# A change to a kernel

A Trainium2 kernel in raw Bass. Each change is traced through the code before it is run; then its result is given, and at the end why.

## The inputs

From the reference program:

~~~python
D_MODEL = 2048
BATCH = 1
SEQ = 256
DEPTH = 1
Q_BLOCK = 128
ROPE_THETA = 10000.0
NORM_EPS = 1e-6
MLA_HEADS = 8
MLA_NOPE_DIM = 128
MLA_ROPE_DIM = 64
MLA_V_DIM = 128
MLA_Q_LORA = 512
MLA_KV_LORA = 256
MLA_OUT = MLA_HEADS * MLA_V_DIM
DIFF_HEADS = 4
DIFF_HEAD_DIM = 128
DIFF_V_DIM = 2 * DIFF_HEAD_DIM
DIFF_W = DIFF_HEADS * 2 * DIFF_HEAD_DIM
DIFF_OUT = DIFF_HEADS * DIFF_V_DIM
MIX_WIDTH = MLA_OUT + DIFF_OUT
IN_SPLITS = (MLA_Q_LORA, MLA_KV_LORA, MLA_ROPE_DIM, DIFF_W, DIFF_W, DIFF_W)
IN_WIDTH = sum(IN_SPLITS)
MEM_TOKENS = 256
X_HEADS = 4
X_HEAD_DIM = 128
X_WIDTH = X_HEADS * X_HEAD_DIM
FFN_HIDDEN = int(math.ceil(8 * D_MODEL / 3 / 256) * 256)
PLE_DIM = 256
HEAD_DIM = 128
ATTN_HEADS = 8
RET_HEADS = 8
ATTN_WIDTH = ATTN_HEADS * HEAD_DIM
RET_WIDTH = RET_HEADS * HEAD_DIM
MIX_WIDTH_2 = ATTN_WIDTH + RET_WIDTH
IN_COLS = 3 * ATTN_WIDTH + 4 * RET_WIDTH
D_FF = -(-(8 * D_MODEL) // (3 * 256)) * 256
MOBA_BLOCK = 256
MOBA_TOPK = 3
MOBA_Q_CHUNK = 32
def setup_inputs(seed=0):
    out = dict(first_inputs(seed))
    for name, value in second_inputs(seed + 1).items():
        if name != "x":
            out[name + "_2"] = value
    return out
def setup_inputs(seed=0):
    import zlib
    import numpy as np
    out = dict(_drawn_inputs(seed))
    spreads = {}
    factors = {'g_q_lat': 8.0,
     'g_kv_lat': 8.0,
     'g_diff_sub': 3.783,
     'g_xattn': 8.0,
     'g_mem': 8.0,
     'g_ffn': 3.384,
     'q_norm_2': 8.0,
     'k_norm_2': 8.0,
     'g_ret_2': 2.997,
     'g_ple_2': 22.25,
     'b_ple_gate_2': 200.0}
    for name, (base, spread) in spreads.items():
        noise = np.random.default_rng([zlib.crc32(name.encode()), seed]).standard_normal(out[name].shape)
        drawn = base * np.exp(spread * noise) if base else spread * noise
        out[name] = __import__('jax').numpy.asarray(drawn.astype(out[name].dtype))
    for name, factor in factors.items():
        out[name] = (out[name] * factor).astype(out[name].dtype)
    return out
~~~

## The kernel

This version passes the check below. Parts that the changes do not touch are left out, as marked.

~~~python
from contextlib import ExitStack, contextmanager
import numpy as np
import concourse.bass as bass
from concourse import mybir
F32 = mybir.dt.float32
F32R = mybir.dt.float32r
I32 = mybir.dt.int32
ALU = mybir.AluOpType
ACT = mybir.ActivationFunctionType
AX = mybir.AxisListType
P = 128
T = 256
TT = T // P
D = 2048
KC = D // P
CB = 4
NB = CB * P
UK = 2
UE = UK * NB
RING = 4
MLA_H, NOPE, ROPE, Q_LAT, KV_LAT = 8, 128, 64, 512, 256
# ... lines 22 to 32 left out
BCOLS = CB * T
NBD = D // NB
# ... lines 35 to 67 left out
    def add(self, n=1):
        self.fixed += n
        return self.value()
# ... lines 71 to 109 left out
def two_blocks(nc: bass.Bass, stream, mem_in, mem_tok, x_in, x_tok, p_in, decay_in, vectors, rows_in,
               head_rows, consts, tables, positions, out):
    with ExitStack() as ctx:
        def sb(name, shape, dt=F32):
            return ctx.enter_context(nc.sbuf_tensor(name, shape, dt))
        def sem(name):
            return ctx.enter_context(nc.semaphore(name))
# ... lines 117 to 120 left out
        norm_hi = sb("norm_hi", [P, KC * T], F32R)
        norm_lo = sb("norm_lo", [P, KC * T], F32R)
        mix_hi = sb("mix_hi", [P, KC * T], F32R)
        mix_lo = sb("mix_lo", [P, KC * T], F32R)
        heads = sb("heads", [P, 14 * BCOLS])
        tmp_a = sb("tmp_a", [P, BCOLS])
        tmp_b = sb("tmp_b", [P, BCOLS])
        tmp_c = sb("tmp_c", [P, BCOLS])
        tmp_d = sb("tmp_d", [P, BCOLS])
# ... lines 130 to 144 left out
        pt = ctx.enter_context(nc.psum_tensor("pt", [P, 2, 2 * T], F32))
# ... lines 146 to 161 left out
        w_hi_ready = sem("w_hi_ready")
        raw_read = sem("raw_read")
        w_used = sem("w_used")
        block_taken = sem("block_taken")
        block_turned = sem("block_turned")
# ... lines 167 to 172 stand in the diff
        squares_ready = sem("squares_ready")
        sums_done = sem("sums_done")
        root_ready = sem("root_ready")
        hi_ready = sem("hi_ready")
        kept_scaled = sem("kept_scaled")
# ... lines 178 to 199 left out
        def chunks(t, first, n=CB):
            return t[:, first * T:(first + n) * T]
        def block_of(t, b):
            return t[:, bass.ds(b * BCOLS, BCOLS)]
        def x_of(b):
            return x[:, :].rearrange("p (t d) -> p t d", t=TT)[:, :, b * NB:(b + 1) * NB]
        def tile_of(t, i):
            return t[:, i * NB:(i + 1) * NB]
        def by_tile(ap):
            return ap.rearrange("p (t n) -> p t n", t=TT)
# ... lines 210 to 227 left out
        def probs_of(n):
            kind, h = JOBS[n]
            if kind == "diff":
                return (tmp_b, tmp_d)[n % 2]
            if kind == "cross":
                return (tmp_a, tmp_b)[h // 2][:, h % 2 * 2 * T:(h % 2 + 1) * 2 * T]
# ... lines 234 to 240 left out
        both_pt = pt[:, :, :].rearrange("p a b -> p (a b)")
# ... lines 242 to 246 left out
        AQ, AK, AV, RQ, RK, RV, RG = 0, 8, 16, 24, 32, 40, 48
        PP = 0
        NU = KC // UK
# ... lines 250 to 252 left out
        TURN_AT = 1
# ... lines 254 to 289 left out
        def _(pool):
# ... lines 291 to 301 left out
            for part in range(2):
                pool.wait_ge(squares_ready, NBD + part * (2 + NBD // 2))
                pool.dma_start(x[:, half:], mem_tok[:, part * half:(part + 1) * half]).then_inc(mem_tok_landed, 16)
# ... lines 305 to 313 left out
            for half in range(2):
                pool.wait_ge(scores_done, N_MOBA + 4 * (half + 1))
                for i, first in enumerate((AQ, AK)):
                    pool.dma_start(chunks(heads, first + half * CB), block_of(decay_in, 2 * i + half))                        .then_inc(decay_landed[half], 16)
# ... lines 318 to 321 left out
        def _(pe):
            units, blocks, operands, evicts, rotated = (Tally() for _ in range(5))
            job = [0]
            norm, mix = (norm_hi, norm_lo), (mix_hi, mix_lo)
            def one_block(n_units, act, k0=0, token_major=False, need=None, mid=None, width=NB, per=UK,
                          by_tile=False, part=None, back=0):
                mids = mid or {}
                act_hi, act_lo = act
                part = part or range(n_units)
# ... lines 331 to 387 left out
            def turns_read():
                if operands.fixed:
                    pe.wait_ge(operand_ready, operands.value())
                if evicts.fixed:
                    pe.wait_ge(heads_ready, evicts.fixed)
            def turn(src, ready=None, n=CB, split=True, kept=False):
# ... lines 394 to 400 left out
                last.then_inc(block_turned, 1)
                operands.add(int(split))
# ... lines 403 to 405 left out
            def turn_hidden():
                turn(of_block(tmp_b))
            def turn_x(b):
                return lambda: turn(lambda c, t: x_of(b)[:, t, c * P:(c + 1) * P])
            def turn_final(b):
                return lambda: turn(of_block(block_of(heads, Y // CB + b)), (final_ready, b + 1))
            def turn_rotated():
                turn(of_block(tmp_a), (rope_ready, rotated.add()), split=False, kept=True)
# ... lines 414 to 418 left out
            def turn_ret(half):
                def src(c, t):
                    at = (RQ + 4 * half + c) * T + t * P
                    return heads[:, at:at + P]
                turn(src, (kept_scaled, 2 + half + 1))
            def turn_keys():
                turn(of_block(chunks(heads, XK)), (keys_scaled, 1), split=False, kept=True)
            def operand_need(base):
                return lambda ki: (operand_ready, base + ki * UK // CB + 1)
            def residual(n_units, act, need=None, first=None, turned=turn_x, first_need=None):
                for b in range(NBD):
                    mid = {TURN_AT: turned(b - 1)} if b else first
                    one_block(n_units, act, token_major=True, need=need if b else first_need or need, mid=mid)
            def output(need, mids):
                early, late = range(NU // 2), range(NU // 2, NU)
# ... lines 434 to 443 stand in the diff
                              mid={TURN_AT: turn_x(NBD - 1)} if g == 0 else None)
                    one_block(NU, norm, token_major=True)
                    base = operands.fixed
                    with turns(pe, n - 1, {units: 2 * NU, blocks: 2, operands: 1}):
                        one_block(NU, norm, token_major=True)
                        one_block(NU, norm, token_major=True)
                        operands.add()
                    down = operand_need(base)
                    nd = n * CB // UK
                    for b in range(NBD):
                        one_block(nd, mix, token_major=True, need=down,
                                  mid={TURN_AT: turn_hidden} if b == 0 and n < CB else None)
                    if n == CB:
                        operands.add()
                    if g == len(GROUPS) - 1:
                        operands.add(NBD - 1)
            def scores(n):
# ... lines 461 to 471 left out
                if kind == "ret":
                    for kk in range(TT):
                        last = pe.matmul(dst[:, kk * (T + P):(kk + 1) * T],
                                         heads[:, (RK + h) * T + kk * P:(RK + h) * T + (kk + 1) * P],
                                         heads[:, (RQ + h) * T + kk * P:(RQ + h + 1) * T],
# ... lines 477 to 548 left out
            one_block(NU, mix, token_major=True, need=lambda ki: (operand_ready, ki + 1 if ki < 2 else ki // 2 + 2))
            one_block(NU, mix, token_major=True)
            one_block(NU, norm, token_major=True, need=operand_need(NBD + 1))
            operands.add(2 * NBD + 1)
            one_block(U_KV, norm, token_major=True, width=KV_W, per=KV_K,
                      mid={2: lambda: turn(of_block(tmp_a), (block_taken, 3))})
            lat = Q_LAT // P // UK
            one_block(lat, mix, need=lambda ki: (operand_ready, 2 * NBD + 2))
            one_block(lat, mix, mid={0: lambda: turn(of_block(tmp_b), (block_taken, 4), n=3, kept=True)})
            for i in range(4):
                one_block(1, mix, k0=CB, token_major=i >= 2, need=lambda ki: (operand_ready, 2 * NBD + 3))
            one_block(lat, mix, token_major=True)
            def whole(mid, act=norm):
                one_block(NU, act, token_major=True, mid=mid)
            whole({1: turn_rotated, 3: lambda: (scores(0), scores(1)), 7: lambda: (transposes(0), transposes(1))})
            for n in range(2, MLA_H, 2):
                whole({3: lambda: (scores(n), scores(n + 1), values(n - 2), values(n - 1)),
# ... lines 566 to 568 left out
            whole({2: lambda: (scores(n), values(n - 2), values(n - 1)), 5: lambda: scores(n + 1)})
            whole({1: lambda: (scores(n + 2), transposes(n), transposes(n + 1)),
                   4: lambda: (scores(n + 3), values(n), values(n + 1))})
            pe.wait_ge(head_split, MLA_H)
            base = operands.fixed
# ... lines 574 to 576 left out
            one_block(NU, norm, need=operand_need(base + 2), mid={TURN_AT: turn_x(NBD - 1)})
            attend(N_CROSS, X_H)
            need = operand_need(operands.fixed)
            residual(CB // UK, mix, need=lambda ki: (head_split, MLA_H + UK * (ki + 1)))
            mlp(need)
            need = operand_need(operands.fixed - (NBD - 1))
            assert blocks.fixed + 1 == B_AQ
            one_block(NU, norm, token_major=True, need=need, mid={TURN_AT: turn_final(NBD - 1)})
            for b in range(4):
                whole({})
            whole({})
            n = N_MOBA
            whole({3: lambda: (scores(n), scores(n + 1)), 7: lambda: (transposes(n), transposes(n + 1))})
            for n in range(N_MOBA + 2, N_RET, 2):
                whole({3: lambda: (scores(n), scores(n + 1), values(n - 2), values(n - 1)),
                       7: lambda: (transposes(n), transposes(n + 1))})
            n = N_RET
            whole({2: lambda: (values(n - 2), values(n - 1))})
            for n in range(N_RET, len(JOBS), 4):
# ... lines 596 to 602 stand in the diff
            mlp(operand_need(base + 2))
            base = operands.fixed - (NBD - 1)
            last = blocks.fixed
            operands.add()
            for b in range(NBD):
                one_block(1, mix, token_major=True, need=lambda ki: (operand_ready, base + NBD),
                          mid={0: lambda: turn(lambda c, t: x_of(NBD - 1)[:, t, c * P:(c + 1) * P],
                                               (block_taken, last))} if b == 1 else None)
            for b in range(NBD):
                one_block(NU, norm, token_major=True, need=lambda ki: (operand_ready, base + NBD + (ki * UK >= 12)),
                          by_tile=b == NBD - 1)
            assert units.fixed == UNITS
        @block.scalar
        def _(act):
            raws, units, taken, rows, turned, hidden, squared_turns, finals, norms = (Tally() for _ in range(9))
            job = [0]
            def take_raw():
# ... lines 620 to 622 left out
                if raws.turn is not None:
# ... lines 624 to 626 left out
            def split(n):
                for _ in range(n):
                    if units.turn is None and units.fixed == UNITS:
# ... lines 630 to 634 left out
                    act.activation(w_hi[:, (units.fixed - 1) % RING, :], src, ACT.Copy).then_inc(w_hi_ready, 1)
            def during(n, at=None):
                for i in range(n):
                    split(1)
                    if at and i in at:
                        at[i]()
            def wait_taken(n=1):
                act.wait_ge(block_taken, taken.add(n))
            def wait_rows():
                act.wait_ge(rows_ready, rows.add())
            def hi_gained(src, dst, b, name, n=CB):
                for c in range(n):
                    last = act.activation(dst[:, bass.ds(b * BCOLS + c * T, T)], src[:, c * T:(c + 1) * T], ACT.Copy,
                                          scale=gain(name, b * CB + c))
                last.then_inc(hi_ready, 1)
            def token_squares(src, which, b, out):
                for t in range(TT):
                    at = t * NBD + b
                    last = act.activation(tile_of(out, t), src[:, t, :], ACT.Square, accum_out=ssq[:, which, at:at + 1])
                last.then_inc(squares_ready, 1)
# ... lines 655 to 670 stand in the diff
                act.wait_ge(w_used, units.value(RING - 1))
                src = acc[:, taken.fixed % 2, :]
                taken.add()
                for t in range(TT):
                    for i in range(parts):
                        at = t * NB + i * width
                        last = act.activation(junk[:, at:at + width], src[:, at:at + width], ACT.Square,
                                              scale=scale[:, t:t + 1] if scale is not None else 1.0,
                                              accum_out=dst[:, t * parts + i:t * parts + i + 1])
                last.then_inc(squares_ready, 1)
            def column_root(r):
                act.wait_ge(mean_ready, norms.add())
                act.activation(r, r, ACT.Sqrt).then_inc(root_ready, 1)
            def output(name, at):
# ... lines 685 to 693 stand in the diff
                src = acc[:, taken.fixed % 2, :]
                taken.add()
                for t in range(TT):
                    last = act.activation(tile_of(tmp_d, t), tile_of(src, t), ACT.Sigmoid, scale=r_col[:, t:t + 1])
                last.then_inc(func_ready, 1)
            def mlp(name, next_name, final=False, beside=None):
                def hidden_hi(i):
                    act.wait_ge(hidden_turned, hidden.add())
                    act.activation(block_of(mix_hi, i), tmp_c[:, :], ACT.Copy).then_inc(hi_ready, 1)
                def last_hidden_hi(i):
                    act.wait_ge(block_turned, turned.add())
                    act.activation(block_of(mix_hi, i), both_pt, ACT.Copy).then_inc(hi_ready, 1)
# ... lines 706 to 709 left out
                for g, n in enumerate(GROUPS):
                    nd = n * CB // UK
                    if g == 0:
                        split(2)
                        turned_hi(NBD - 1, name)
# ... lines 715 to 720 left out
                    gate()
                    up()
                    with turns(act, n - 1, {units: 2 * NU, raws: 2 * NU, taken: 2, hidden: 1}) as i:
# ... lines 724 to 726 left out
                        gate()
                        up()
                    last = g == len(GROUPS) - 1
                    for b in range(NBD):
# ... lines 731 to 739 left out
                        if b and last:
                            x_hi_turned(b - 1, next_name)
                        split(nd - 5)
                        if last:
                            wait_taken()
                            token_squares(x_of(b), 0, b, tmp_a)
                        else:
                            taken.add()
                        if last and final:
                            act.wait_ge(final_ready, finals.add())
                            token_squares(by_tile(block_of(heads, Y // CB + b)), 1, b, tmp_d)
# ... lines 751 to 780 left out
            def keep(n):
# ... lines 782 to 794 left out
                else:
                    act.activation(chunks(mix_hi, h, 1), po[:, n % 2, 0:T], ACT.Copy).then_inc(hi_ready, 1)
# ... lines 797 to 833 left out
            act.activation(tmp_c[:, SINES], tmp_c[:, SINES], ACT.Sin).then_inc(func_ready, 1)
# ... lines 835 to 851 left out
            act.wait_ge(block_turned, turned.add())
# ... lines 853 to 858 left out
            act.wait_ge(block_turned, turned.add())
# ... lines 860 to 863 left out
            for half in range(2):
                rows_ = slice(half * P // 2, (half + 1) * P // 2)
# ... lines 866 to 878 left out
            during(NU, {0: lambda: mem_squares(0), 1: lambda: evicted(QR), 2: lambda: mem_squares(1),
                        3: lambda: exps_of(0), 7: lambda: copies_of(0)})
            during(NU, {2: lambda: mem_squares(2), 3: lambda: exps_of(2), 4: lambda: keep_of(0),
                        5: lambda: mem_squares(3), 7: lambda: copies_of(2)})
            during(NU, {2: lambda: column_root(r_mem), 3: lambda: exps_of(4),
                        4: lambda: keep_of(2), 7: lambda: copies_of(4)})
            during(NU, {3: lambda: exps_of(6), 4: lambda: keep_of(4), 5: lambda: evicted(XK),
                        7: lambda: copies_of(6)})
            n = MLA_H
            during(NU, {2: lambda: exps(n), 3: lambda: keep_of(n - 2),
                        5: lambda: exps(n + 1)})
            during(NU, {1: lambda: (copies_of(n), exps(n + 2)), 4: lambda: (exps(n + 3), keep_of(n)),
                        7: lambda: column_root(r_head[:, 0, 0:4])})
            output("g_xattn", {0: lambda: copies_of(n + 2), 2: lambda: keep_of(n + 2),
                               3: lambda: kept_hi(8, "g_diff_sub", (0, 1, 0, 1)),
                               5: lambda: column_root(r_head[:, 1, 0:4]),
                               7: lambda: kept_hi(12, "g_diff_sub", (0, 1, 0, 1))})
            split(2)
            turned_hi(NBD - 1, "g_xattn")
# ... lines 898 to 902 left out
            act.activation(chunks(heads, XQ + 2, 2), acc[:, taken.fixed % 2, 2 * T:], ACT.Copy)\
# ... lines 904 to 907 left out
            for b in range(NBD):
                split(CB // UK)
                if b:
                    turned_hi(b - 1, "g_ffn")
                wait_taken()
                token_squares(x_of(b), 0, b, tmp_c)
            mlp("g_ffn", "g_mix_2", True)
            def head_squares():
                block_squares(head_sq[:, 0, :], tmp_b, 4, P)
            def head_root():
                column_root(r_head[:, 0, :])
            during(NU, {1: lambda: (turned_hi(NBD - 1, "g_mix_2"), column_root(r_final)), 2: lambda: column_root(r_col),
                        6: head_squares, 7: head_root})
            for b in range(3):
                during(NU, {6: head_squares, 7: head_root})
            during(NU)
            during(NU)
            n = N_MOBA
            during(NU, {3: lambda: exps_of(n), 7: lambda: copies_of(n)})
            for b in range(3):
                n = N_MOBA + 2 * (b + 1)
                during(NU, {3: lambda: exps_of(n), 4: lambda: keep_of(n - 2),
                            7: lambda: copies_of(n)})
            n = N_RET
            during(NU, {2: lambda: keep_of(n - 2)})
            during(NU, {3: lambda: keep_of(n), 5: lambda: keep_of(n + 2), 7: lambda: column_root(r_head[:, 0, :])})
# ... lines 934 to 940 stand in the diff
                act.activation(mix_hi[:, 0:2 * T], tab[:, 0:2 * T], ACT.Copy).then_inc(hi_ready, 1)
            mlp("g_ffn_2", "g_ple_2", beside=embedding_hi)
            split(2)
            turned_hi(NBD - 1, "g_ple_2")
            split(1)
# ... lines 946 to 948 left out
            for b in range(NBD - 1):
                split(NU)
                wait_taken()
                act.activation(tmp_b[:, :], tmp_a[:, :], ACT.Sigmoid).then_inc(func_ready, 1)
            split(NU)
            for t in range(TT):
# ... lines 955 to 958 left out
                act.activation(tile_of(tmp_b, t), tile_of(tmp_a, t), ACT.Sigmoid).then_inc(func_ready, 1)
            assert units.fixed == UNITS and raws.fixed == UNITS
        @block.vector
        def _(dve):
            raws, units, ends, taken, his, squared, sums, roots_n, funcs, rows, own, evicted, roped, moved = (
# ... lines 964 to 970 left out
            def split(n):
                for _ in range(n):
                    if units.turn is None and units.fixed == UNITS:
# ... lines 974 to 979 left out
            def during(n, at=None):
                for i in range(n):
                    split(1)
                    if at and i in at:
                        at[i]()
# ... lines 985 to 1024 left out
            def turned_low(b, name):
                low_gained(both_pt, (norm_hi, norm_lo), b, name)
            def column_norm(name, n_units):
# ... lines 1028 to 1030 left out
                turned_low(NBD - 1, name)
# ... lines 1032 to 1047 left out
            def low_gained(src, dst, b, name, n=CB, first=0, done=operand_ready):
                dve.wait_ge(hi_ready, his.add())
                dst_hi, dst_lo = dst
                for c in range(n):
                    at = bass.ds(b * BCOLS + (first + c) * T, T)
                    last = dve.scalar_tensor_tensor(out=dst_lo[:, at], in0=src[:, c * T:(c + 1) * T],
                                                    scalar=gain(name, b * CB + c), in1=dst_hi[:, at].bitcast(F32),
                                                    op0=ALU.mult, op1=ALU.subtract)
                last.then_inc(done, 1)
            def rotated_from(src, cos, sin, d, took_by=None):
                by = dict(t=TT, d=d)
                half = d // 2
                src, prod, turned = (t.rearrange("p (t h d) -> p t h d", **by) for t in (src, tmp_a[:, :], tmp_b[:, :]))
# ... lines 1061 to 1066 left out
                dve.tensor_tensor(turned[:, :, :, 0:half], src[:, :, :, half:d], sin[:, :, :, 0:half], ALU.mult)
                (took_by or link)(dve.tensor_tensor(turned[:, :, :, half:d], src[:, :, :, 0:half], sin[:, :, :, half:d],
                                                    ALU.mult))
                dve.tensor_tensor(tmp_a[:, :], tmp_a[:, :], tmp_b[:, :], ALU.add).then_inc(rope_ready, 1)
                roped.add()
            def rotate(n_units, cos, sin, d=P):
                rotated_from(block_end(n_units), cos, sin, d, took)
            def turn_quarters(dst, rows, quarters):
# ... lines 1075 to 1102 stand in the diff
                dve.wait_ge(func_ready, funcs.add())
# ... lines 1104 to 1110 stand in the diff
                    split(1)
                    split(NU - 1)
                    take_times(NU, tmp_b, tmp_a)
                    split(1)
                for g, n in enumerate(GROUPS):
                    nd = n * CB // UK
                    if g == 0:
                        column_norm(name, NU)
                        dve.sem_inc(rows_ready, 1)
                        rows.add()
                    else:
                        split(NU - 1)
                    gate()
# ... lines 1124 to 1126 left out
                    with turns(dve, n - 1, {units: 2 * NU, raws: 2 * NU, ends: 2 * NU, taken: 2, funcs: 1,
# ... lines 1128 to 1133 left out
                        hidden_low(i, tmp_c[:, :])
                        split(NU - 6)
                        gate()
                        up()
                    last = g == len(GROUPS) - 1
                    for b in range(NBD):
                        if b and last:
                            if final:
                                dve.wait_ge(final_ready, b)
# ... lines 1143 to 1149 stand in the diff
                            split(1)
                            low_gained(tmp_c[:, :], (norm_hi, norm_lo), b - 1, next_name)
                        elif b == 0 and n == CB:
                            split(1)
                            turn_hidden(range(2))
# ... lines 1155 to 1157 left out
                            hidden_low(n - 1, tmp_c[:, :])
                        else:
                            split(2)
                            if b == 0:
                                hidden_low(n - 1, both_pt)
# ... lines 1163 to 1167 left out
                        if last and final:
                            if b == 0:
                                dve.wait_ge(final_landed, 16)
                            dve.tensor_tensor(by_tile(block_of(heads, Y // CB + b)), x_of(b), row_of(G_ROW, b),
# ... lines 1172 to 1174 left out
            def maxima(n):
# ... lines 1176 to 1178 left out
                if kind == "ret":
# ... lines 1180 to 1183 left out
                    dst = tmp_c[:, n % 2 * 2 * T:(n % 2 + 1) * 2 * T]
# ... lines 1185 to 1206 left out
            def normalise(n):
# ... lines 1208 to 1215 left out
                if kind == "diff":
                    link(dve.tensor_scalar(sum_[:, TT:w], sum_[:, TT:w], lam[:, 0:1], None, ALU.mult))
                    for t in range(TT):
                        p2 = chunks(prob, TT + t, 1)
                        last = dve.tensor_scalar(p2, p2, sum_[:, TT + t:TT + t + 1], None, ALU.mult)
                    link(last)
                    for t in range(TT):
                        last = dve.scalar_tensor_tensor(out=chunks(prob, t, 1), in0=chunks(prob, t, 1),
                                                        scalar=sum_[:, t:t + 1], in1=chunks(prob, TT + t, 1),
# ... lines 1225 to 1230 left out
            def split_head(n):
                kind, h = JOBS[n]
                if kind in SPLIT:
                    low(chunks(mix_lo, h, 1), po[:, n % 2, 0:T], chunks(mix_hi, h, 1), head_split)
# ... lines 1235 to 1242 left out
            def diff_scale(half):
                column_inverse(r_head[:, half, 0:4])
                link(dve.tensor_scalar(r_head[:, half, 0:4], r_head[:, half, 0:4], 1.0 - LAMBDA_INIT, None, ALU.mult))
                o = chunks(heads, DQ + 4 * half).rearrange("p (i d) -> p i d", d=2 * P)
                r = r_head[:, half, 0:4].rearrange("p (i o) -> p i o", o=1).broadcast_to([P, 4, 2 * P])
                dve.tensor_tensor(o, o, r, ALU.mult).then_inc(kept_scaled, 1)
            def ret_norm(half):
                by_row = chunks(heads, RQ + 4 * half).rearrange("p (i d) -> p i d", d=P)
                column_inverse(r_head[:, half, :])
                r = r_head[:, half, :].rearrange("p (i o) -> p i o", o=1).broadcast_to([P, 4 * TT, P])
                link(dve.tensor_tensor(by_row, by_row, r, ALU.mult))
            def ret_gate(half):
# ... lines 1255 to 1264 stand in the diff
            dve.memset(ones[:, :], 1.0).then_inc(ones_ready, 1)
            dve.memset(chunks(heads, KR, 1)[P // 2:P, :], 0.0)
            dve.memset(chunks(heads, KR + 1, 1)[0:P // 2, :], 0.0)
            dve.wait_ge(vec_landed, 16)
            dve.tensor_tensor(lam[:, 0:2], vec[:, VCOL["lambda_q1"]:VCOL["lambda_q1"] + 2],
                              vec[:, VCOL["lambda_k1"]:VCOL["lambda_k1"] + 2], ALU.mult).then_inc(lam_ready, 1)
            def mem_low(i):
                dve.wait_ge(hi_ready, his.add())
                for c in range(*MEM_PARTS[i]):
                    last = dve.scalar_tensor_tensor(out=chunks(mix_lo, c, 1), in0=chunks(heads, MEM_IN + c, 1),
                                                    scalar=gain("g_mem", c), in1=chunks(mix_hi, c, 1).bitcast(F32),
                                                    op0=ALU.mult, op1=ALU.subtract)
                last.then_inc(operand_ready, 1)
            def x_low(b):
                low_gained(block_of(heads, X_IN // CB + b), (norm_hi, norm_lo), b, "g_mix")
# ... lines 1280 to 1284 left out
            dve.wait_ge(rows_ready, rows.add())
            dve.wait_ge(con_landed, 2 * 16)
            n = TT * N_FREQ
            angle, turn_n, cosines, sines = (tmp_c[:, i * n:(i + 1) * n] for i in range(4))
# ... lines 1289 to 1295 left out
            for part in TWO_PI_PARTS:
                link(dve.scalar_tensor_tensor(out=angle, in0=turn_n, scalar=-part, in1=angle, op0=ALU.mult,
# ... lines 1298 to 1301 left out
            rows.add()
# ... lines 1303 to 1307 left out
            take_plain(NU, chunks(heads, XK))
# ... lines 1309 to 1313 left out
            take_plain(NU, chunks(heads, XV))
# ... lines 1315 to 1320 left out
            rows.add()
# ... lines 1322 to 1347 left out
            key, spare, turned = (chunks(tmp_d, i, 1)[:, 0:TT * ROPE] for i in range(3))
# ... lines 1349 to 1391 left out
            def scale_memory(first):
                for t in range(TT):
                    rows_ = tile_of(chunks(heads, first), t)
# ... lines 1395 to 1446 left out
            def gained_tables():
                dve.wait_ge(tab_landed, 16)
                dve.wait_ge(gains_landed, 16)
                for i, (cos, sin) in enumerate(((cos_q, sin_q), (cos_k, sin_k))):
# ... lines 1451 to 1453 left out
                    for half in range(2):
                        to, by = slice(half * P // 2, (half + 1) * P // 2), slice((1 - half) * P // 2, (2 - half) * P // 2)
                        last = dve.tensor_tensor(by_tok[2][:, :, to], by_tok[3][:, :, to], g[:, :, by], ALU.mult)
# ... lines 1457 to 1481 left out
            def rotate_normed(cos, sin):
# ... lines 1483 to 1486 left out
                took(dve.tensor_tensor(tmp_c[:, :].rearrange("p (i d) -> p i d", d=P),
                                       src.rearrange("p (i d) -> p i d", d=P), r, ALU.mult))
                rotated_from(tmp_c[:, :], cos, sin, P)
            def final_rows(t):
                for i in range(NBD):
                    dve.tensor_scalar(x_of(i)[:, t, :], tile_of(block_of(heads, Y // CB + i), t), r_final[:, t:t + 1],
# ... lines 1493 to 1495 left out
            during(NU, {1: lambda: column_mean(r_final, 0), 2: lambda: (turned_low(NBD - 1, "g_mix_2"), final_inverse()),
# ... lines 1497 to 1499 left out
            for first, tables_ in ((AQ, (cos_q, sin_q)), (AQ + CB, (cos_k, sin_k)), (AK, (cos_k, sin_k))):
                during(NU, {**by_quarter(first), 6: token_head_mean, 7: lambda: rotate_normed(*tables_)})
            during(NU, {**by_quarter(AK + CB), 6: lambda: take_token_major(NU, AV, 8 * P, 0, r_col),
                        7: lambda: final_rows(0)})
            during(NU, {6: lambda: take_token_major(NU, AV, 8 * P, 1, r_col), 7: lambda: final_rows(1)})
            n = N_MOBA
            during(NU, {3: lambda: maxima_of(n), 5: lambda: normalise_of(n), 6: rotate_ret,
                        7: lambda: first_turn(RQ)})
            for n in range(N_MOBA + 2, N_RET, 2):
                first = RQ + (n - N_MOBA) // 2 * CB
                during(NU, {0: lambda: second_turn(first - CB), 1: lambda: maxima_of(n), 4: lambda: normalise_of(n),
                            5: lambda: split_heads(n - 2), 6: rotate_ret, 7: lambda: first_turn(first)})
            n = N_RET
            during(NU, {0: lambda: second_turn(RK + CB), 3: lambda: split_heads(n - 2), 6: lambda: take_token_major(NU, RV, 8 * P, 0, r_col)})
            during(NU, {1: lambda: maxima_of(n), 3: lambda: maxima_of(n + 2),
                        6: lambda: (take_token_major(NU, RV, 8 * P, 1, r_col),
# ... lines 1516 to 1522 stand in the diff
                low(mix_lo[:, 0:2 * T], tab[:, 0:2 * T], mix_hi[:, 0:2 * T])
            mlp("g_ffn_2", "g_ple_2", beside=embedding_low)
            column_mean(r_col, 0)
            for b in range(NBD):
                take_plain(1, block_of(heads, PP // CB + b))
                split(1)
                if b == 1:
                    turned_low(NBD - 1, "g_ple_2")
# ... lines 1531 to 1533 left out
            def biased(src, b, t):
                return dve.scalar_tensor_tensor(out=tile_of(tmp_a, t), in0=tile_of(src, t), scalar=r_col[:, t:t + 1],
                                                in1=tile_of(heads[:, B_ROW * T:B_ROW * T + D], b), op0=ALU.mult,
                                                op1=ALU.add)
            for b in range(NBD - 1):
# ... lines 1539 to 1544 left out
                link(dve.tensor_tensor(tmp_b[:, :], tmp_b[:, :], block_of(heads, b), ALU.mult))
                dve.tensor_tensor(x_of(b), x_of(b), by_tile(tmp_b[:, :]), ALU.add).then_inc(out_ready, 1)
# ... lines 1547 to 1551 left out
            for t in range(TT):
                dve.wait_ge(func_ready, funcs.add())
                gated, added = tile_of(tmp_b, t), tile_of(block_of(heads, b), t)
                link(dve.tensor_tensor(gated, gated, added, ALU.mult))
                dve.tensor_tensor(x_of(b)[:, t, :], x_of(b)[:, t, :], gated, ALU.add).then_inc(out_ready, 1)
            assert units.fixed == UNITS and raws.fixed == UNITS
def weight_units(w, columns=None):
    if columns is not None:
# ... lines 1560 to 1575 left out
def mlp_units(gate, up, down):
    parts, b0 = [], 0
    for n in GROUPS:
        g = weight_units(gate[:, b0 * NB:(b0 + n) * NB]).reshape(n, -1, P, UE)
        u = weight_units(up[:, b0 * NB:(b0 + n) * NB]).reshape(n, -1, P, UE)
        parts += [part for pair in zip(g, u) for part in pair]
# ... lines 1582 to 1653 left out
~~~

## The check

Each version is built for the chip and then run in the instruction-level simulator with its race detector on. The run must end, and the outputs must be finite and agree with the reference within bounds. A version can fail by a data race, a semaphore race, a deadlock, NaN or inf, wrong values, a read of memory that it has not written, or a refusal by the build. The simulator fills memory that was never written with NaN and refuses most reads of bytes that still belong to an earlier tile. The race detector takes semaphore waits and drains, with what follows from them, as order. Queue order serves between TensorE's matmuls and transposes, except in the row-tile case below; on another engine it does not order a compute instruction's write after an earlier compute instruction's read, whatever the distance. It also counts as data races, when nothing orders them, two engines on one PSUM bank and 32-partition quadrant, reads included; two matmuls from different row tiles of one tiling mode into one bank and quadrant; and two Pool instructions in which different Q7 cores both read or both write the same 16 partitions, the cores being counted from each operand's start partition. A wait on an engine's compute instruction covers its earlier compute instructions. Most reads of SBUF or PSUM bytes last written under another tensor's name are refused, padding included.

## Change 1, to the kernel above

~~~diff
--- before.py
+++ after.py
@@ -167,6 +167,7 @@
         hidden_turned = sem("hidden_turned")
         x_turned = sem("x_turned")
         rows_turned = sem("rows_turned")
+        kept_turned = sem("kept_turned")
         final_ready = sem("final_ready")
         mean_ready = sem("mean_ready")
         rows_ready = sem("rows_ready")
@@ -434,10 +435,10 @@
                 one_block(NU, mix, token_major=True, mid=mids, part=early)
                 one_block(NU, mix, token_major=True, mid={ki - 4: mids[ki] for ki in mids if ki >= 4}, part=early)
                 one_block(NU, mix, token_major=True, need=need, part=late, back=1)
-                one_block(NU, mix, token_major=True, part=late, mid={5: turn_x(0)})
+                one_block(NU, mix, token_major=True, part=late)
                 for b in range(2, NBD):
                     one_block(NU, mix, token_major=True)
-                operands.add(2)
+                operands.add(3)
             def mlp(need):
                 for g, n in enumerate(GROUPS):
                     one_block(NU, norm, token_major=True, need=need if g == 0 else None,
@@ -596,7 +597,8 @@
                 whole({1: lambda: (scores(n), scores(n + 1)),
                        3: lambda: (values(n), values(n + 1), scores(n + 2), scores(n + 3)),
                        5: lambda: (values(n + 2), values(n + 3))})
-            whole({5: lambda: turn_ret(0)})
+            whole({})
+            operands.add()
             pe.wait_ge(head_split, nth(len(JOBS), SPLIT))
             base = operands.fixed - 1
             output(lambda ki: (operand_ready, base + ki * UK // CB - 1), {3: lambda: turn_ret(1)})
@@ -655,16 +657,20 @@
             def turned_hi(b, name):
                 act.wait_ge(block_turned, turned.add())
                 hi_gained(both_pt, norm_hi, b, name)
-            def x_hi_turned(b, name):
+            def x_hi_turned(b, name, src=tmp_c):
                 act.wait_ge(x_turned, squared_turns.add())
-                hi_gained(tmp_c[:, :], norm_hi, b, name)
+                hi_gained(src[:, :], norm_hi, b, name)
             def evicted(first):
                 act.wait_ge(block_turned, turned.add())
                 act.activation(chunks(heads, first), both_pt, ACT.Copy).then_inc(heads_ready, 1)
-            def kept_hi(first, name, gains):
-                act.wait_ge(block_turned, turned.add())
+            def kept_hi(first, name, gains, src=None):
+                if src is None:
+                    src = both_pt
+                    act.wait_ge(block_turned, turned.add())
+                else:
+                    act.wait_ge(kept_turned, 1)
                 for c, g in enumerate(gains):
-                    last = act.activation(chunks(mix_hi, first + c, 1), chunks(both_pt, c, 1), ACT.Copy,
+                    last = act.activation(chunks(mix_hi, first + c, 1), chunks(src, c, 1), ACT.Copy,
                                           scale=gain(name, g))
                 last.then_inc(hi_ready, 1)
             def block_squares(dst, junk, parts, width, scale=None):
@@ -685,9 +691,10 @@
                 def squares(b):
                     wait_taken()
                     token_squares(x_of(b), 0, b, tmp_a)
-                during(2 * NU, {**at, 11: lambda: squares(0), 13: lambda: turned_hi(0, name), 15: lambda: squares(1)})
+                during(2 * NU, {**at, 11: lambda: squares(0), 15: lambda: squares(1)})
                 for b in range(2, NBD):
-                    during(NU, {4: lambda: x_hi_turned(b - 1, name)})
+                    during(NU, {0: lambda: x_hi_turned(0, name, tmp_d) if b == 2 else None,
+                                5: lambda: x_hi_turned(b - 1, name)})
                     squares(b)
             def gate():
                 act.wait_ge(w_used, units.value(RING - 1))
@@ -934,7 +941,7 @@
             taken.add(8)
             during(NU, {3: lambda: keep_of(n + 4), 5: lambda: keep_of(n + 6), 6: gate,
                         7: lambda: column_root(r_head[:, 1, :])})
-            during(NU, {5: lambda: kept_hi(8, "g_ret_2", range(4)), 6: gate})
+            during(NU, {5: lambda: kept_hi(8, "g_ret_2", range(4), tmp_c), 6: gate})
             output("g_ffn_2", {3: lambda: kept_hi(12, "g_ret_2", range(4, 8))})
             def embedding_hi():
                 act.wait_ge(p_landed, 16)
@@ -1075,28 +1082,39 @@
                 for to in quarters:
                     for of in range(P // 32):
                         to_rows = dst[to * 32:(to + 1) * 32, :].rearrange("p (c t n) -> p t c n", t=TT, c=CB)
-                        src = rows[of * 32:(of + 1) * 32, :, :].rearrange("p t (c n) -> p t c n", c=CB)
                         last = dve.transpose(to_rows[:, :, :, of * 32:(of + 1) * 32],
-                                             src[:, :, :, to * 32:(to + 1) * 32])
+                                             rows[of * 32:(of + 1) * 32, :, :, to * 32:(to + 1) * 32])
                 return last
+            def by_row(ap):
+                return ap.rearrange("p t (c n) -> p t c n", c=CB)
+            def turn_kept(quarter):
+                rows_ = chunks(heads, RQ).rearrange("p (c t n) -> p t c n", c=CB, t=TT)
+                last = turn_quarters(tmp_c[:, :], rows_, (quarter,))
+                if quarter == 3:
+                    last.then_inc(kept_turned, 1)
             def turn_rows(first, quarters):
                 if quarters[0] == 0:
                     dve.wait_ge(rope_ready, roped.fixed)
-                last = turn_quarters(chunks(heads, first), by_tile(tmp_a[:, :]), quarters)
+                last = turn_quarters(chunks(heads, first), by_row(by_tile(tmp_a[:, :])), quarters)
                 if quarters[-1] == 3:
                     last.then_inc(rows_turned, 1)
                     moved.add()
             def turn_x(b, quarter):
-                last = turn_quarters(tmp_c[:, :], x_of(b), (quarter,))
+                last = turn_quarters((tmp_c if b else tmp_d)[:, :], by_row(x_of(b)), (quarter,))
                 if quarter == 3:
                     last.then_inc(x_turned, 1)
             def output(name, at):
                 def take(b, n_units=NU):
                     take_added(n_units, b)
                     squared.add()
-                during(2 * NU, {**at, 10: lambda: take(0, 12), 14: lambda: (turned_low(0, name), take(1, 4))})
+                during(2 * NU, {**at, 10: lambda: take(0, 12),
+                                **{11 + i: lambda i=i: turn_x(0, i) for i in range(3)},
+                                14: lambda: (turn_x(0, 3), take(1, 4))})
+                def first_low():
+                    low_gained(tmp_d[:, :], (norm_hi, norm_lo), 0, name)
                 for b in range(2, NBD):
-                    during(NU, {**{i: lambda i=i: turn_x(b - 1, i) for i in range(4)},
+                    during(NU, {0: first_low if b == 2 else lambda: None,
+                                **{1 + i: lambda i=i: turn_x(b - 1, i) for i in range(4)},
                                 5: lambda: low_gained(tmp_c[:, :], (norm_hi, norm_lo), b - 1, name),
                                 6: lambda: take(b)})
             def gate(dst=tmp_a):
@@ -1104,7 +1122,7 @@
                 take_times(NU, dst, tmp_d)
             def mlp(name, next_name, final=False, aside=None, beside=None):
                 def turn_hidden(quarters):
-                    return turn_quarters(tmp_c[:, :], by_tile(tmp_b[:, :]), quarters)
+                    return turn_quarters(tmp_c[:, :], by_row(by_tile(tmp_b[:, :])), quarters)
                 def hidden_low(i, src):
                     low(block_of(mix_lo, i), src, block_of(mix_hi, i))
                 def up():
@@ -1143,7 +1161,7 @@
                             rows_ = by_tile(block_of(heads, Y // CB + b - 1)) if final else x_of(b - 1)
                             for quarter in range(4):
                                 split(1)
-                                turned = turn_quarters(tmp_c[:, :], rows_, (quarter,))
+                                turned = turn_quarters(tmp_c[:, :], by_row(rows_), (quarter,))
                             turned.then_inc(x_turned, 1)
                             if beside and b == NBD - 1:
                                 beside()
@@ -1255,10 +1273,10 @@
                 by_head = chunks(heads, RQ + 4 * half).rearrange("p (h t d) -> p h t d", h=4, d=P)
                 gate_ = chunks(heads, RG + 4 * half).rearrange("p (t h d) -> p h t d", h=4, d=P)
                 dve.tensor_tensor(by_head, by_head, gate_, ALU.mult).then_inc(kept_scaled, 1)
-            def kept_low(first, name, gains):
+            def kept_low(first, name, gains, rows_=both_pt):
                 dve.wait_ge(hi_ready, his.add())
                 for c, g in enumerate(gains):
-                    last = dve.scalar_tensor_tensor(out=chunks(mix_lo, first + c, 1), in0=chunks(both_pt, c, 1),
+                    last = dve.scalar_tensor_tensor(out=chunks(mix_lo, first + c, 1), in0=chunks(rows_, c, 1),
                                                     scalar=gain(name, g), in1=chunks(mix_hi, first + c, 1).bitcast(F32),
                                                     op0=ALU.mult, op1=ALU.subtract)
                 last.then_inc(operand_ready, 1)
@@ -1516,7 +1534,9 @@
                                     head_mean(P, EPS, DIFF_H + R_H // 2, 0))})
             during(NU, {0: lambda: ret_norm(0), 1: lambda: maxima_of(n + 4), 3: lambda: maxima_of(n + 6),
                         6: lambda: (head_mean(P, EPS, DIFF_H + R_H, 1), gate(chunks(heads, RG)))})
-            during(NU, {0: lambda: (ret_gate(0), ret_norm(1)), 6: lambda: kept_low(8, "g_ret_2", range(4)),
+            during(NU, {0: lambda: (ret_gate(0), ret_norm(1)),
+                        **{1 + i: lambda i=i: turn_kept(i) for i in range(4)},
+                        6: lambda: kept_low(8, "g_ret_2", range(4), tmp_c),
                         7: lambda: (gate(chunks(heads, RG + CB)), ret_gate(1))})
             output("g_ffn_2", {4: lambda: kept_low(12, "g_ret_2", range(4, 8))})
             def embedding_low():
~~~

### Trace

1. The diff, in order:
   - Semaphore list: new semaphore `kept_turned`.
   - PE `output`: mid `turn_x(0)` dropped, `operands.add(2)` becomes 3.
   - PE second block: `turn_ret(0)` dropped, `operands.add()` in its place.
   - ACT: `x_hi_turned` and `kept_hi` take a source. `kept_hi` with a source waits `kept_turned >= 1`.
   - ACT `output`: `turned_hi(0)` at 13 becomes `x_hi_turned(0, name, tmp_d)` at trip b=2, index 0. The later `x_hi_turned` moves from 4 to 5.
   - ACT call: `kept_hi(8, "g_ret_2", range(4), tmp_c)`.
   - DVE `turn_quarters`: now takes a four-dimensional source. New `by_row` and `turn_kept`. `turn_x(0)` goes to tmp_d.
   - DVE `output`: turns of x block 0 at 11..14, its low part at b=2 index 0, other turns at 1..4.
   - DVE `mlp`: the `turn_quarters` calls are wrapped in `by_row`.
   - DVE `kept_low`: takes a source. `turn_kept` runs at 1..4 and `kept_low` reads tmp_c at 6.

2. Semaphore space. One more name is added to the named list. The Trainium skill gives 256 semaphores per core, of which some are reserved, and the printed ones are a few dozen. No SBUF or PSUM is added.

3. Does `turn_quarters` still address the same elements? Before: `rows[of*32:.., :, :]` split into `p t c n`, then sliced at `to*32`. Now `by_row` splits first and the slice follows, giving the same elements for x_of, tmp_a, tmp_b and Y. For `turn_kept`, `chunks(heads, RQ)` is 4*256 columns viewed `(c t n) -> t c n`, so element (c,t,n) lies at (RQ+c)*256 + t*128 + n. The dropped `turn_ret(0)` read `at = (RQ + c)*T + t*P`, the same place. For to=0, of=3 the source is partitions 96..127, columns 0..31, and the destination is partitions 0..31, columns 96..127 of each (c,t) block. That is the transpose in 32-by-32 pieces, fp32 in SBUF on VectorE, as the skill describes for the DVE path. All 16 pieces per block are covered by quarters 0..3. Values agree.

4. Does `turn_kept(0)` read finished bytes? At index 0 DVE runs `ret_gate(0)`, which writes RQ..RQ+3 with only `.then_inc(kept_scaled, 1)` and no wait. The Trainium skill warns that DRAIN does not make a same-engine read-after-write safe. `ret_norm(1)` follows, ending in `link(dve.tensor_tensor(by_row, by_row, r, ALU.mult))`. Elsewhere `link` stands between a write and an immediate read, as in the `diff_scale` chain, so it waits on its instruction. A wait on a later instruction covers the earlier gate product. Index 1 therefore reads ordered data.

5. Is tmp_c free at that time? In `maxima`, the ret branch holds `dst = tmp_c[:, n % 2 * 2 * T:...]`, the ret weights that PE `values` reads. The last such jobs are N_RET+6 and N_RET+7, whose values PE issues at mid 5 of the second whole. DVE then calls `head_mean(P, EPS, DIFF_H + R_H, 1)` at index 6 of the same block. By its argument it waits for all R_H kept heads. ACT's `keep_of(n + 6)` at 5 reads po after those values. Even apart from that, ret_norm(1) needs the mean over the second half's heads, all products of those values. Thus DVE is past the PE reads before index 1 of the next block. The body of `head_mean` is left out.

6. Consumers of tmp_c. Quarter 3 runs after DVE index 4 and raises `kept_turned` to 1. ACT waits for 1 at its index 5, writes mix_hi 8..11 and increments `hi_ready`. DVE index 6 waits on `his.add()`. DVE reaches index 4 without needing ACT index 5, so there is no cycle. Only one increment and one wait exist, so no count is ambiguous. The wait on the last transpose covers the first three quarters. ACT's gate at 6 writes tmp_d, not tmp_c. The next write to tmp_c is `turn_x(1, 0)` in `output` at b=2, after the hi_ready wait for ACT's read and after several `took` waits (a `took` replaces a `link` in `rotate`, so it waits too) for DVE's own read.

7. Counts on PE. Formerly `turn_ret(0)` incremented block_turned and added one operand; ACT added one to `turned`. Now PE does neither turn, ACT skips `turned.add()` through the source branch, and `operands.add()` stands in. `base = operands.fixed - 1` is unchanged. `turn_ret(1)` asks for kept_scaled 2+1+1 = 4: two from diff, two from ret gates. In `output` one block_turned is lost on PE and one `turned.add()` on ACT, for both calls. Operand increments for x blocks 0, 1, 2 are three, matching `operands.add(3)`. The order stays kept 8, kept 12, x0, x1, x2, so `operand_need(base + 2)` asks base+3 for x0 as before.

8. Could PE overwrite pt too early? The next turn after `output` is `turn_x(NBD - 1)`; `turns_read` waits operand_ready for all three x lows, which come after the last pt reads. No pt reader is left uncovered.

9. x block 0 on DVE. Index 10 runs `take(0, 12)`, then split, then quarters 0..2 at 11..13 and quarter 3 at 14 before `take(1, 4)`. Is x_of(0) settled by 11? The take ends in a `took`; mlp likewise turns `x_of(b - 1)` after a take. ACT's squares at 11 only read x. Quarter 3 makes x_turned 1 for this call. ACT at b=2 index 0 takes that count, and index 5 takes the next from `turn_x(1, 3)` at DVE index 4. hi_ready increments appear as x0, x1, and DVE waits at 0 and 5 in that order.

10. tmp_d. First call: `probs_of` gives tmp_d to odd diff jobs, read by PE `transposes`. ACT does `copies_of(n + 2)` at index 0 and DVE's take at 10 waits for a PE block end issued later, so those reads are over. Second call: ACT's sigmoid wrote tmp_d and DVE's `gate(chunks(heads, RG + CB))` read it at index 7 of the preceding block, with func_ready waited and `took` after. Afterwards the next printed writer is ACT's gate in mlp, beyond several block takes that follow DVE's low read. ACT's own earlier read is ordered through hi_ready, DVE, and block_taken.

11. Dictionary keys. In DVE `output`, keys 10..14 override `at`. The second call passes only 4. The first call's DVE `at` is left out; ACT's has 0..7. `b` in the immediate lambdas is current. `0: first_low if b == 2 else lambda: None` parses as intended. For b=3, `x_hi_turned(0, ...)` is not called.

12. Remaining doubt: the Pool and sync lines left out might wait on an absolute block_turned count or on a turned block before loading rows into heads; the printed ones use squares_ready and scores_done, whose order is unchanged.

13. Weighing: no printed line produces a fault. The riskiest new access is `turn_kept(0)`, reading RQ after an unlinked gate product and writing tmp_c after PE's value reads. It is closed by the link in `ret_norm(1)` and by the head mean over all kept heads. The forecast is a pass.

Verdict before the run: it passes the check (chance of passing: 81 in 100).

### Result

The version passed the check. It also gave the right result on a Trainium2 chip.

## Why change 1 passed

A near version failed with a data race:

~~~text
RaceCondition: Single-core race (core 0)
WRITE(tmp_c) without proper synchronization with prior op READ(tmp_c) which is DVE instruction #417, but this WRITE is only synchronized with DVE instructions through #414.
Prior Instruction I-15178 : DVE TensorScalarPtr wait:S[hi_ready]>=22 out=[dt.float32r@norm_lo_set:[[4096, 128], [1, 256]]] in=[dt.float32@tmp_c_set:[[1024, 128], [1, 256]], dt.float32@vec_set+22:[[132, 128], [1, 1]], dt.float32@norm_hi_set:[[4096, 128], [1, 256]]] op0=AluOpType.mult reverse0=False op1=AluOpType.subtract reverse1=False apply_transpose=False is_tensor_scalar_addr=False is_scalar_tensor_tensor=True is_tensor_tensor_scan=False negate_second_output=False 
[cut]
~~~

From that version to this one:

~~~diff
--- before.py
+++ after.py
@@ -658,7 +658,7 @@
                 act.wait_ge(block_turned, turned.add())
                 hi_gained(both_pt, norm_hi, b, name)
-            def x_hi_turned(b, name):
+            def x_hi_turned(b, name, src=tmp_c):
                 act.wait_ge(x_turned, squared_turns.add())
-                hi_gained(tmp_c[:, :], norm_hi, b, name)
+                hi_gained(src[:, :], norm_hi, b, name)
             def evicted(first):
                 act.wait_ge(block_turned, turned.add())
@@ -694,5 +694,5 @@
                 during(2 * NU, {**at, 11: lambda: squares(0), 15: lambda: squares(1)})
                 for b in range(2, NBD):
-                    during(NU, {0: lambda: x_hi_turned(0, name) if b == 2 else None,
+                    during(NU, {0: lambda: x_hi_turned(0, name, tmp_d) if b == 2 else None,
                                 5: lambda: x_hi_turned(b - 1, name)})
                     squares(b)
@@ -1101,5 +1101,5 @@
                     moved.add()
             def turn_x(b, quarter):
-                last = turn_quarters(tmp_c[:, :], by_row(x_of(b)), (quarter,))
+                last = turn_quarters((tmp_c if b else tmp_d)[:, :], by_row(x_of(b)), (quarter,))
                 if quarter == 3:
                     last.then_inc(x_turned, 1)
@@ -1112,5 +1112,5 @@
                                 14: lambda: (turn_x(0, 3), take(1, 4))})
                 def first_low():
-                    low_gained(tmp_c[:, :], (norm_hi, norm_lo), 0, name)
+                    low_gained(tmp_d[:, :], (norm_hi, norm_lo), 0, name)
                 for b in range(2, NBD):
                     during(NU, {0: first_low if b == 2 else lambda: None,
~~~

The tightest place is `output` at b == 2 on the Vector queue. Index 0 runs `first_low`, which reads turned x block 0. Index 1 runs `turn_x(1, 0)`, which writes tmp_c. Only a `split(1)` is printed between them.

The check's rule, given with the check, is that queue order on this engine does not order a write after an earlier read. The Vector engine therefore needs a wait that covers its own read, or an explicit drain.

The near version had `low_gained(tmp_c[:, :], (norm_hi, norm_lo), 0, name)` in `first_low` and `turn_quarters(tmp_c[:, :], by_row(x_of(b)), (quarter,))` in `turn_x`. Its message names the read: DVE instruction #417, waiting hi_ready >= 22, from the start of tmp_c into the start of norm_lo. That fits chunk 0 of `first_low`. The write was synchronized only through #414. The writer is cut off; it is likely the first transpose of `turn_x(1, 0)`.

Here `(tmp_c if b else tmp_d)[:, :]` puts block 0 in tmp_d. `first_low` and `x_hi_turned(0, name, tmp_d)` read it there. The writes at index 1 then touch no byte that index 0 reads. Blocks 1 and 2 still share tmp_c, but between the low read at index 5 of b == 2 and the next turn stands `take(b)` at index 6.

The trace in hindsight. The forecast was right. Steps 9 and 10 placed block 0 in tmp_d and found its later writers. Neither asked what that separation buys, a tmp_c read at index 0 beside a tmp_c write at index 1. Step 13 ranked `turn_kept(0)` as the riskiest access instead, so the pass was reached without naming the tightest pair. Step 6 did cover earlier tmp_c reads before `turn_x(1, 0)`.

Left-out lines carry part of steps 4, 5, 9 and 10: the bodies of `link`, `head_mean`, `take_added` and `take_times`. Step 12's doubt about unseen Pool and sync waits is settled for this run by the pass, as is step 11's about the unseen keys of `at`.

To carry over. When turns move to the Vector engine and are pipelined through a scratch buffer, check each new write there against that engine's own last read of the same buffer: a wait, an explicit drain or a different buffer must separate them, since the checker does not take queue order for it.
